# A change to a kernel

A Trainium2 kernel in Tile for eight cores. Each change is traced through the code before it is run; then its result is given, and at the end why.

## The inputs

From the reference program:

~~~python
D_MODEL = 2048
BATCH = 1
SEQ = 512
DEPTH = 1
D_MIX = D_MODEL
ATT_WIDTH = D_MIX // 2
ATT_HEADS = 16
ATT_HEAD_DIM = ATT_WIDTH // ATT_HEADS
DILATED_PATTERNS = ((128, 1), (512, 4), (2048, 16))
GLA_WIDTH = D_MIX - ATT_WIDTH
GLA_HEADS = 4
GLA_KEY_WIDTH = GLA_WIDTH // 2
GLA_DK = GLA_KEY_WIDTH // GLA_HEADS
GLA_DV = GLA_WIDTH // GLA_HEADS
GLA_GATE_RANK = 16
GLA_GATE_NORM = 16.0
GLA_CHUNK = 64
REL_BUCKETS = 32
REL_MAX_DIST = 1024
EPS = 1e-6
NEG_INF = -1e30
PROJ_SIZES = (ATT_WIDTH, ATT_WIDTH, ATT_WIDTH, ATT_WIDTH,
              GLA_KEY_WIDTH, GLA_KEY_WIDTH, GLA_WIDTH, GLA_WIDTH,
              GLA_GATE_RANK, GLA_GATE_RANK)
PROJ_COLS = int(sum(PROJ_SIZES))
PROJ_SPLITS = [int(s) for s in np.cumsum(PROJ_SIZES)[:-1]]
kernel_name = "hybrid_dilated_attn_gla_block"
_drawn_inputs = setup_float32
def setup_float32(seed: int = 0) -> dict:
    key = jax.random.key(0)
    ks = jax.random.split(key, 14)
    f32 = jnp.float32
    x = jax.random.normal(ks[0], (BATCH, SEQ, D_MODEL), f32)
    c = jax.random.normal(ks[1], (BATCH, D_MODEL), f32)
    w_cond = jax.random.normal(ks[2], (DEPTH, D_MODEL, 3 * D_MODEL), f32) * (0.5 * D_MODEL ** -0.5)
    b_cond = jax.random.normal(ks[3], (DEPTH, 3 * D_MODEL), f32) * 0.02
    w_in = jax.random.normal(ks[4], (DEPTH, D_MODEL, PROJ_COLS), f32) * (D_MODEL ** -0.5)
    gla_gate_up_fwd = jax.random.normal(ks[5], (DEPTH, GLA_GATE_RANK, GLA_KEY_WIDTH), f32) * (GLA_GATE_RANK ** -0.5)
    gla_gate_bias_fwd = jax.random.normal(ks[6], (DEPTH, GLA_KEY_WIDTH), f32) * 0.01
    gla_gate_up_bwd = jax.random.normal(ks[7], (DEPTH, GLA_GATE_RANK, GLA_KEY_WIDTH), f32) * (GLA_GATE_RANK ** -0.5)
    gla_gate_bias_bwd = jax.random.normal(ks[8], (DEPTH, GLA_KEY_WIDTH), f32) * 0.01
    gla_norm_gain = 1.0 + 0.02 * jax.random.normal(ks[9], (DEPTH, GLA_WIDTH), f32)
    rel_bias = jax.random.normal(ks[10], (REL_BUCKETS, ATT_HEADS), f32) * 0.5
    w_out = jax.random.normal(ks[11], (DEPTH, D_MIX, D_MODEL), f32) * (D_MIX ** -0.5)
    final_gain = 1.0 + 0.02 * jax.random.normal(ks[12], (D_MODEL,), f32)
    return {"x": x, "c": c, "w_cond": w_cond, "b_cond": b_cond, "w_in": w_in,
            "gla_gate_up_fwd": gla_gate_up_fwd, "gla_gate_bias_fwd": gla_gate_bias_fwd,
            "gla_gate_up_bwd": gla_gate_up_bwd, "gla_gate_bias_bwd": gla_gate_bias_bwd,
            "gla_norm_gain": gla_norm_gain, "rel_bias": rel_bias, "w_out": w_out,
            "final_gain": final_gain}
def setup_float32(seed=0):
    import zlib
    import numpy as np
    out = dict(_drawn_inputs(seed))
    spreads = {}
    factors = {'b_cond': 3.817,
     'gla_gate_up_fwd': 3.991,
     'gla_gate_bias_fwd': 49.709,
     'gla_gate_up_bwd': 3.325,
     'gla_gate_bias_bwd': 42.043,
     'gla_norm_gain': 29.018,
     'rel_bias': 5.499,
     'final_gain': 8.358}
    for name, (base, spread) in spreads.items():
        noise = np.random.default_rng([zlib.crc32(name.encode()), seed]).standard_normal(out[name].shape)
        drawn = base * np.exp(spread * noise) if base else spread * noise
        out[name] = __import__('jax').numpy.asarray(drawn.astype(out[name].dtype))
    for name, factor in factors.items():
        out[name] = (out[name] * factor).astype(out[name].dtype)
    return out
def setup_inputs():
    return {k: jnp.asarray(v).astype(jnp.bfloat16) for k, v in setup_float32(0).items()}
~~~

## The kernel

This version passes the check below.

~~~python
import numpy as np
import ml_dtypes
from concourse import mybir
import concourse.bass as bass
from concourse.libnrt import PhysicalAddress, get_dma_mask_from_physical, logical_to_physical_core_id
BF = mybir.dt.bfloat16
F32 = mybir.dt.float32
U16 = mybir.dt.uint16
ACT = mybir.ActivationFunctionType
ALU = mybir.AluOpType
GROUP = [list(range(8))]
EPS = 1e-6
def input_shard_spec():
    return {}
def _bucket(rel):
    n = np.abs(rel)
    large = 8 + (np.log(np.maximum(n, 1) / 8) / np.log(1024 / 8) * 8).astype(np.int32)
    large = np.minimum(large, 15)
    return np.where(rel > 0, 16, 0) + np.where(n < 8, n, large)
def _constants():
    delta = np.arange(1024) - 511
    bucket = _bucket(delta)
    onehot = np.zeros((35, 1024), np.float32)
    onehot[bucket, np.arange(1024)] = 1.0
    count = (np.abs(delta) <= 64).astype(np.int32)
    count += (delta % 4 == 0) & (np.abs(delta) <= 256)
    count += delta % 16 == 0
    logc = np.where(count > 0, np.log(np.maximum(count, 1)), -1e30).astype(np.float32)
    rest = logc.copy()
    for r in range(32, 35):
        onehot[r] = rest.astype(ml_dtypes.bfloat16).astype(np.float32)
        rest = np.where(count > 0, rest - onehot[r], 0).astype(np.float32)
    j = np.arange(128)[:, None]
    i = np.arange(128)[None, :]
    bf = ml_dtypes.bfloat16
    tri = np.stack([np.eye(128), np.eye(128)[::-1], j <= i, j >= i, (j - i) % 64 == 0], axis=1).astype(bf)
    return onehot.astype(bf), tri
def kernel(tc, ins, outs):
    nc = tc.nc
    onehot_d, tri_d = [nc.inline_tensor(a, name=n) for a, n in zip(_constants(), ("onehot", "tri"))]
    fdram = nc.dram_tensor("fdram", [2, 1024], F32)
    x = ins["x"][0]
    wc = ins["w_cond"][0].rearrange("(p j) n -> p j n", j=16)
    wi = ins["w_in"][0].rearrange("(k p) n -> p k n", p=128)
    wo_d = ins["w_out"][0].rearrange("(k p) n -> p k n", p=128)
    out = outs[0][0]
    pid = nc.sync.partition_id()
    pidg = nc.gpsimd.partition_id()
    nc.scalar.preload_act_table_set("natural_log_exp_and_others")
    def after(a, b, kind=mybir.DependencyClass.Sync):
        tc.add_manual_dep(a.ins, b.ins.name, mybir.DependencyInfo(kind, mybir.DependencyReason.DATA), reason="pace")
    def order(a, b):
        after(a, b, mybir.DependencyClass.NoSync)
    with tc.sbuf_pool(name="sb", bufs=1) as sb, tc.psum_pool(name="ps", bufs=2) as ps:
        def T(shape, dt, name, bufs=1, tag=None):
            return sb.tile(shape, dt, name=name, bufs=bufs, tag=tag or name)
        def acc(shape, name):
            return ps.tile(shape, F32, name=name, tag="acc", bufs=4)
        def sps(shape, name):
            return ps.tile(shape, F32, name=name, tag="s", bufs=2)
        def trp(shape, name):
            return ps.tile(shape, BF, name=name, tag="tr", bufs=2)
        xab = [T([128, 2, 8, 2, 2, 64], BF, f"xab{i}", tag=f"xab{i}") for i in range(2)]
        mod = T([128, 8, 4], F32, "mod")
        wlrg = T([128, 8, 64], BF, "wlrg")
        ssg = T([128, 4], F32, "ssg")
        gvt = T([128, 4, 128], BF, "gvt")
        ggt = T([128, 4, 128], BF, "ggt")
        aall = [T([128, 8, 128], BF, f"aall{b}") for b in range(4)]
        zall = [T([128, 8, 130], F32, f"zall{b}") for b in range(4)]
        x1 = T([128, 1024], BF, "x1")
        nc.sync.dma_start(out=x1[:], in_=x[bass.ds(pid * 64, 64), :].rearrange("t (h f) -> h t f", h=2))
        tri = T([128, 5, 128], BF, "tri")
        nc.scalar.dma_start(out=tri[:], in_=tri_d[:, :, :])
        ident, flip = tri[:, 0, :], tri[:, 1, :]
        cT = T([128, 16], BF, "cT")
        nc.scalar.dma_start(out=cT[:], in_=ins["c"][0].rearrange("(p j) -> p j", j=16))
        onehot = T([35, 1024], BF, "onehot")
        nc.scalar.dma_start(out=onehot[:], in_=onehot_d[:, :])
        wlr = T([128, 64], BF, "wlr")
        wT1 = T([128, 16, 256], BF, "wT1")
        wlrp = T([128, 16, 128], BF, "wlrp")
        nc.gpsimd.memset(wlrp[:], 0.0)
        wcs = T([128, 16, 512], BF, "wcs", tag="big")
        for js in (slice(0, 4), slice(4, 8), slice(8, 12), slice(12, 14), slice(14, 16)):
            for lo, off in ((256, 0), (0, 2048)):
                nc.sync.dma_start(out=wcs[:, js, lo:lo + 256], in_=wc[:, js, bass.ds(pid * 256 + off, 256)])
        brow = T([1, 2, 256], BF, "brow")
        nc.gpsimd.dma_start(out=brow[:], in_=ins["b_cond"][0:1].rearrange("o (t n) -> o t n", t=3)[:, 0:2, bass.ds(pidg * 256, 256)])
        rel = T([35, 2], BF, "rel")
        nc.vector.memset(rel[:], 1.0)
        nc.gpsimd.dma_start(out=rel[0:32, :], in_=ins["rel_bias"][:, bass.ds(pidg * 2, 2)])
        nc.gpsimd.dma_start(out=wlr[:].rearrange("p (j n) -> p j n", j=2), in_=wi[:, bass.ds(pidg * 2, 2), 7168:7200])
        up = T([128, 2, 128], BF, "up")
        nc.vector.memset(up[:], 0.0)
        ones = T([1, 1], BF, "ones")
        nc.vector.memset(ones[:], 1.0)
        one128 = T([128, 128], BF, "one128")
        nc.vector.memset(one128[:], 1.0)
        zero4 = T([128, 4], BF, "zero4")
        nc.vector.memset(zero4[:], 0.0)
        nc.vector.memset(zero4[:, 0:2], 1.0)
        epst = T([128, 1], F32, "epst")
        nc.vector.memset(epst[:], EPS)
        lns = T([128, 1], F32, "lns")
        nc.vector.memset(lns[:], float(np.log(128.0 ** -0.5)))
        nhalf = T([128, 4], F32, "nhalf")
        nc.vector.memset(nhalf[:], -0.5)
        lrT = T([128, 512], BF, "lrT")
        aq = [T([128, 512], BF, f"aq{h}") for h in range(2)]
        lr1 = T([128, 64], BF, "lr1")
        nc.vector.memset(lr1[:], 0.0)
        nc.vector.memset(lr1[32:33, :], 1.0)
        pair = T([128, 128], F32, "pair")
        nc.vector.tensor_copy(pair[:], tri[:, 4, :])
        ce = T([128, 16], F32, "ce")
        nc.scalar.activation(ce[:], cT[:], ACT.Exp, scale=-1.0)
        nc.vector.tensor_scalar_add(ce[:], ce[:], 1.0)
        nc.vector.reciprocal(ce[:], ce[:])
        sc = T([128, 16], BF, "sc")
        nc.vector.tensor_mul(sc[:], ce[:], cT[:])
        sq = T([128, 1024], BF, "sq")
        ssx = T([128, 1], F32, "ssx")
        rx = T([128, 1], F32, "rx")
        nc.scalar.activation(sq[:], x1[:], ACT.Square, accum_out=ssx[:])
        pss = sps([128, 1], "pss")
        nc.tensor.matmul(pss[:], pair[:], ssx[:], start=True, stop=True)
        nc.scalar.activation(rx[:], pss[:], ACT.Ln, bias=epst[:], scale=1.0 / 2048)
        nc.scalar.activation(rx[:], rx[:], ACT.Exp, scale=-0.5)
        xn = T([128, 1024], BF, "xn")
        nc.vector.tensor_scalar(xn[:], x1[:], rx[:], None, ALU.mult)
        xT1 = [T([128, 4, 128], BF, f"xT1{i}") for i in range(2)]
        for i in range(2):
            tp = trp([128, 4, 128], "tp")
            for j in range(4):
                itp = nc.tensor.transpose(tp[:, j, :], xn[:, (4 * i + j) * 128:(4 * i + j + 1) * 128], ident)
            if i == 0:
                nc.vector.tensor_copy(xT1[i][:], tp[:])
            else:
                nc.scalar.copy(xT1[i][:], tp[:])
        gq = T([128, 512], BF, "gq")
        gk = T([128, 512], BF, "gk")
        gall = T([128, 8, 512], BF, "gall")
        shared = [t[:] for t in (*xab, mod, wlrg, lrT, gvt, ggt, gq, gk, ssg, gall, *aall, *zall)]
        with tc.collective(replica_groups=GROUP, shared_outs=shared, sems=22) as cc:
            sems = iter(cc.sems)
            def send(dst, srct):
                sem = next(sems)
                n = cc.remote_dma_broadcast_einops(dst, srct, remote_sem=sem, repeat="R p f -> S p R f")
                return lambda: cc.wait_inc(sem, n, acquire=[dst])
            def chip(arm):
                rank = arm.logical % 8
                return rank, [PhysicalAddress.from_phys(logical_to_physical_core_id(arm.logical - rank + r, 0)) for r in range(8)]
            def to(arm, pa):
                return dict(pid=pa.pnc, routing_id=pa.rid, dma_engine_mask=get_dma_mask_from_physical(arm.pa.phys, pa.phys))
            def arms():
                for arm in tc.SwitchCoreId([mybir.EngineType.Pool], n=128):
                    rank, pas = chip(arm)
                    def put(r, dst, src_, sem):
                        cc.remote_dma(dst, src_, remote_sem=sem, **to(arm, pas[r]))
                        return get_dma_mask_from_physical(arm.pa.phys, pas[r].phys).bit_count()
                    yield rank, pas, put
            def send_root(dst, srct):
                sem = next(sems)
                for rank, pas, put in arms():
                    put(0, dst[:, rank, :], srct, sem)
                    if rank == 0:
                        n = sum(get_dma_mask_from_physical(p.phys, pas[0].phys).bit_count() for p in pas)
                        cc.wait_inc(sem, n, acquire=[dst])
            def gather_x(i, q, k=None):
                if k is not None:
                    return send(xab[i][:, q, :, k].rearrange("p r b c -> p r (b c)"), xT1[i][:, 2 * q + k, :])
                return send(xab[i][:, q].rearrange("p r a b c -> p r (a b c)"), xT1[i][:, 2 * q:2 * q + 2, :].rearrange("p a b -> p (a b)"))
            rx = [gather_x(0, 0)]
            pm = sps([128, 4], "pm")
            order(nc.tensor.matmul(pm[:], ident, zero4[:], start=True, stop=False, skip_group_check=True), itp)
            bro = [brow[:, 1, 0:128], brow[:, 1, 128:256], brow[:, 0, 0:128], brow[:, 0, 128:256]]
            for n in range(4):
                nc.tensor.matmul(pm[:, n:n + 1], bro[n], ones[:], start=False, stop=False, skip_group_check=True)
            for j in range(16):
                for n in range(4):
                    ipm = nc.tensor.matmul(pm[:, n:n + 1], wcs[:, j, n * 128:(n + 1) * 128], sc[:, j:j + 1],
                                     start=False, stop=(j == 15 and n == 3), skip_group_check=True)
                if j == 7:
                    ipm7 = ipm
            mod1 = T([128, 4], F32, "mod1")
            modi = nc.vector.tensor_copy(mod1[:], pm[:])
            rmod = send(mod[:], mod1[:])
            rx.append(gather_x(0, 1))
            fss = []
            for hf in range(2):
                cols = slice(hf * 512, (hf + 1) * 512)
                pf = sps([2, 512], "pf")
                ipf = nc.tensor.matmul(pf[:], rel[:], onehot[:, cols], start=True, stop=True)
                order(ipf, ipm)
                fs = T([2, 512], F32, "fs", tag="sbt", bufs=2)
                ifs = nc.scalar.copy(fs[:], pf[:])
                fss.append(fs)
                if hf == 0:
                    ifs0 = ifs
            rx.append(gather_x(1, 0))
            after(cc.last_trigger, ifs)
            for hf in range(2):
                order(nc.gpsimd.dma_start(out=fdram[:, hf * 512:(hf + 1) * 512], in_=fss[hf][:]), cc.last_trigger)
            gn = T([128, 1], BF, "gn")
            ign = nc.gpsimd.dma_start(out=gn[:], in_=ins["gla_norm_gain"][0, bass.ds(pidg * 128, 128)].unsqueeze(1))
            order(ign, cc.last_trigger)
            for k in range(2):
                rx.append(gather_x(1, 1, k))
                order(cc.last_trigger, ign)
            hcol = (pidg // 2) * 128
            order(nc.gpsimd.dma_start(out=up[0:16, 0, :], in_=ins["gla_gate_up_fwd"][0, :, bass.ds(hcol, 128)]), cc.last_trigger)
            order(nc.gpsimd.dma_start(out=up[16:32, 1, :], in_=ins["gla_gate_up_bwd"][0, :, bass.ds(hcol, 128)]), cc.last_trigger)
            order(nc.gpsimd.dma_start(out=up[32:33, 0, :], in_=ins["gla_gate_bias_fwd"][0:1, bass.ds(hcol, 128)]), cc.last_trigger)
            iup = nc.gpsimd.dma_start(out=up[32:33, 1, :], in_=ins["gla_gate_bias_bwd"][0:1, bass.ds(hcol, 128)])
            order(iup, cc.last_trigger)
            rwlr = send(wlrg[:], wlr[:])
            order(cc.last_trigger, ign)
            rx[0]()
            rmod()
            for r in rx[1:]:
                r()
            def wload(name, off, gate=None):
                w = T([128, 16, 128], BF, name, tag="w", bufs=3)
                i = nc.sync.dma_start(out=w[:], in_=wi[:, :, bass.ds(off, 128)])
                if gate is not None:
                    after(i, gate)
                return w
            wi2 = ins["w_in"][0].rearrange("(h k p) n -> p h k n", p=128, h=2)
            wT1h = wT1[:].rearrange("p (h k) n -> p h k n", h=2)
            for lo, hi, gates in ((0, 2, (ipm7, ipm)), (2, 4, (ipm, ipm)), (4, 6, (ipm, ipm)), (6, 8, (ipm, ipm))):
                for h in range(2):
                    i = nc.sync.dma_start(out=wT1h[:, h, lo:hi, 0:256], in_=wi2[:, h, lo:hi, bass.ds((pid // 2) * 256 + (pid % 2) * 1024 + 5120, 256)])
                    after(i, gates[h])
            w2 = T([128, 2, 16, 128], BF, "w2", tag="xab1")
            wav, wag = w2[:, 0], w2[:, 1]
            KORDER = [q * 2 + h * 8 + k for q in range(3) for h in range(2) for k in range(2)] + [6, 7, 14, 15]
            hT = T([128, 16, 512], BF, "hT")
            for n, kt in enumerate(KORDER):
                src_ = xab[(kt % 8) // 4][:, (kt % 4) // 2, :, kt % 2, kt // 8, :]
                dst = hT[:, kt, :].rearrange("p (r t) -> p r t", r=8)
                s1, s2 = mod[:, kt // 2, kt % 2:kt % 2 + 1], mod[:, kt // 2, 2 + kt % 2:3 + kt % 2]
                if n in (2, 5, 8, 11):
                    nc.scalar.activation(dst, src_, ACT.Identity, bias=s2, scale=s1)
                else:
                    ihT = nc.vector.tensor_scalar(dst, src_, s1, s2, ALU.mult, ALU.add)
            wt = T([128, 512], BF, "wt")
            nc.vector.memset(wt[:], 0.0)
            for t in aq:
                order(nc.vector.memset(t[:], 0.0), ihT)
            wf = acc([128, 512], "wf")
            for n in range(2):
                iwf = nc.tensor.matmul(wf[:], wt[:, 0:128], wt[:], start=(n == 0), stop=(n == 1))
                order(iwf, ipf)
            pT1 = [acc([128, 256], "pT1") for _ in range(4)]
            plr = sps([128, 64], "plr")
            rwlr()
            nc.scalar.copy(wlrp[:, :, 0:32], wlrg[:].rearrange("p r (j n) -> p (r j) n", j=2))
            for n, kt in enumerate(KORDER):
                for b in range(4):
                    iT1 = nc.tensor.matmul(pT1[b][:], hT[:, kt, b * 128:(b + 1) * 128], wT1[:, kt, :], start=(n == 0), stop=(n == 15))
                    if n == 0 and b == 0:
                        order(iT1, iwf)
                    if n == 4 and b == 0:
                        iT4 = iT1
            hown = T([128, 16, 64], BF, "hown")
            hTh, hoh = [t[:].rearrange("p (h k) n -> p h k n", h=2) for t in (hT, hown)]
            for ks in (slice(0, 6), slice(6, 8)):
                order(nc.gpsimd.tensor_copy(hoh[:, :, ks, :], hTh[:, :, ks, bass.ds(pidg * 64, 64)]), iup)
            for n, kt in enumerate(KORDER):
                iplr = nc.tensor.matmul(plr[:], wlrp[:, kt, :], hown[:, kt, :], start=(n == 0), stop=(n == 15))
                if n == 0:
                    order(iplr, iT1)
            iT1 = iplr
            wg1 = T([128, 16, 128], BF, "wg1", tag="w", bufs=3)
            for q in range(2):
                for h in range(2):
                    ks = slice(8 * h + 4 * q, 8 * h + 4 * q + 4)
                    i = nc.sync.dma_start(out=wg1[:, ks, :], in_=wi[:, ks, bass.ds((pid % 2) * 512 + (pid // 2) * 128 + 4096, 128)])
                    after(i, iT4)
            K = tc.keep_in_program_order
            ev = T([128, 2, 4, 128], BF, "ev")
            ilr = K(nc.vector.tensor_copy(lr1[0:32, :], plr[0:32, :]))
            waq = T([128, 16, 128], BF, "waq", tag="w", bufs=3)
            for h, gate in ((0, ihT), (1, ilr)):
                for q in range(2):
                    ks = slice(8 * q + 4 * h, 8 * q + 4 * h + 4)
                    after(nc.sync.dma_start(out=waq[:, ks, :], in_=wi[:, ks, bass.ds(pid * 128, 128)]), gate)
            rlr = send(lrT[:].rearrange("p (r t) -> p r t", r=8), lr1[:])
            rlr()
            for b in range(4):
                iev = K(nc.scalar.copy(ev[:, :, b, :], pT1[b][:, 0:256].rearrange("p (s f) -> p s f", s=2)))
            wak = wload("wak", pid * 128 + 1024, iev)
            sv, sg = next(sems), next(sems)
            for rank, pas, put in arms():
                t, sem = (ggt, sg) if rank % 2 else (gvt, sv)
                for half in range(2):
                    put(rank - rank % 2 + half, t[:], ev[:, half], sem)
            cc.wait_inc(sv, 16, acquire=[gvt[:]])
            cc.wait_inc(sg, 16, acquire=[ggt[:]])
            def part(w, p, lo, hi, cols=slice(0, 512)):
                for n in range(lo, hi):
                    kt = KORDER[n]
                    i = K(nc.tensor.matmul(p[:], w[:, kt, :], hT[:, kt, cols], start=(n == 0), stop=(n == 15)))
                    if n == 0:
                        order(i, iT1)
            pg = sps([128, 512], "pg")
            part(wg1, pg, 0, 8)
            pzs = []
            for d in range(2):
                pz = acc([128, 512], "pz")
                K(nc.tensor.matmul(pz[:], up[:, d, :], lrT[:], start=True, stop=True))
                u = T([128, 512], F32, "u", bufs=2)
                K(nc.scalar.activation(u[:], pz[:], ACT.Abs))
                K(nc.scalar.activation(u[:], u[:], ACT.Exp, scale=-1.0))
                K(nc.scalar.activation(u[:], u[:], ACT.Ln, bias=1.0))
                pzs.append((pz, u))
            part(wg1, pg, 8, 16)
            gqk1 = T([128, 512], BF, "gqk1")
            igqk = K(nc.scalar.copy(gqk1[:], pg[:]))
            sq_sem, sk_sem = next(sems), next(sems)
            for rank, pas, put in arms():
                t, sem = (gk, sk_sem) if rank % 2 else (gq, sq_sem)
                for half in range(2):
                    put(rank - rank % 2 + half, t[:], gqk1[:], sem)
            cc.wait_inc(sq_sem, 16, acquire=[gq[:]])
            cc.wait_inc(sk_sem, 16, acquire=[gk[:]])
            M = T([128, 2, 896], F32, "M", tag="xab0")
            iM = K(nc.gpsimd.dma_start(out=M[:], in_=bass.AP(fdram, 0, [[1, 128], [1024, 2], [1, 896]])))
            after(iM, igqk)
            for t in zall:
                K(nc.gpsimd.memset(t[:], 0.0))
            for h, gate in ((0, iev), (1, igqk)):
                after(nc.sync.dma_start(out=w2[:, 0, 8 * h:8 * h + 8, :], in_=wi[:, 8 * h:8 * h + 8, bass.ds(pid * 128 + 2048, 128)]), gate)
            pq = acc([128, 512], "pq")
            part(waq, pq, 0, 16)
            fac = {}
            for d in range(2):
                pz, u = pzs[d]
                g = T([128, 512], F32, "g", bufs=2)
                K(nc.vector.scalar_tensor_tensor(g[:], pz[:], 0.0, u[:], ALU.min, ALU.subtract))
                cs = T([128, 513], F32, f"cs{d}")
                nc.vector.memset(cs[:, 0:1], 0.0)
                K(nc.vector.tensor_tensor_scan(cs[:, 1:513], g[:], g[:], 0.0, ALU.add, ALU.bypass))
                C = cs[:, 1:513] if d == 0 else cs[:, 0:512]
                m = T([128, 4], F32, f"m{d}")
                K(nc.vector.tensor_copy(m[:], cs[:, 64:512:128]))
                D = T([128, 4, 128], F32, "D", bufs=2)
                K(nc.vector.tensor_tensor(D[:], C.rearrange("p (c i) -> p c i", c=4), m[:].unsqueeze(2).to_broadcast([128, 4, 128]), ALU.subtract))
                sq_ = 1.0 / 16 if d == 0 else -1.0 / 16
                fq = T([128, 512], BF, f"fq{d}")
                fk = T([128, 512], BF, f"fk{d}")
                ifk = K(nc.scalar.activation(fk[:], D[:].rearrange("p c i -> p (c i)"), ACT.Exp, scale=-sq_))
                K(nc.scalar.activation(fq[:], D[:].rearrange("p c i -> p (c i)"), ACT.Exp, scale=sq_, bias=lns[:]))
                dm = T([128, 3], F32, f"dm{d}")
                K(nc.vector.tensor_tensor(dm[:], m[:, 1:4], m[:, 0:3], ALU.subtract))
                f = T([128, 3], F32, f"f{d}")
                ifac = K(nc.scalar.activation(f[:], dm[:], ACT.Exp, scale=1.0 / 16))
                if d == 0:
                    ifac0 = ifk
                fac[d] = (fq, fk, f)
            pqr = pq[:].rearrange("p (b t) -> p b t", b=4)[:, :, ::-1]
            iaq = K(nc.scalar.activation(aq[0][0:64, :].rearrange("p (b t) -> p b t", b=4), pqr[0:64], ACT.Copy, scale=0.125))
            wg = T([128, 16, 256], BF, "wg")
            after(nc.sync.dma_start(out=wg[:], in_=wc[:, :, bass.ds(pid * 256 + 4096, 256)]), ifac0)
            bg = T([128, 2], BF, "bg")
            for n in range(2):
                after(nc.sync.dma_start(out=bg[:, n:n + 1], in_=ins["b_cond"][0, bass.ds(pid * 256 + 4096 + n * 128, 128)].unsqueeze(1)), ifac0)
            pk = sps([128, 512], "pk")
            ak = T([128, 512], BF, "ak")
            wo = T([128, 16, 256], BF, "wo", tag="wT1")
            after(nc.sync.dma_start(out=wo[:, 8:16, :], in_=wo_d[:, 8:16, bass.ds(pid * 256, 256)]), iaq)
            for lo in (0, 8):
                after(nc.sync.dma_start(out=wag[:, lo:lo + 4, :], in_=wi[:, lo:lo + 4, bass.ds(pid * 128 + 3072, 128)]), iaq)
            big2 = T([128, 8192], BF, "big2", tag="big")
            PTall = big2[:, 0:4096].rearrange("p (u k t) -> p u k t", u=8, k=4)
            av = T([128, 4, 128], BF, "av")
            sag = T([128, 512], F32, "sag")
            sgg = T([128, 4, 128], F32, "sgg")
            sps_, dens, rds, PTs, Ps = {}, {}, {}, {}, {}
            def S(u):
                b, h = divmod(u, 2)
                sps_[u] = sps([128, 512], "s")
                K(nc.tensor.matmul(sps_[u][:], aq[h][:, b * 128:(b + 1) * 128], ak[:], start=True, stop=True))
            sbts = {}
            def Xv(u):
                b, h = divmod(u, 2)
                if h == 0:
                    dens[b] = T([128, 2], F32, "den", bufs=4)
                sbt = T([128, 512], F32, "sbt", bufs=2)
                nm = T([128, 1], F32, "nm", bufs=4)
                K(nc.vector.tensor_tensor_reduce(sbt[:], sps_[u][:], M[:, h, 384 - 128 * b:896 - 128 * b], -1.0, 3e38, ALU.add, ALU.min, accum_out=nm[:]))
                sbts[u] = sbt, nm
            def Xa(u):
                b, h = divmod(u, 2)
                sbt, nm = sbts[u]
                Ps[u] = T([128, 512], BF, "P", bufs=2)
                K(nc.scalar.activation(Ps[u][:], sbt[:], ACT.Exp, bias=nm[:], scale=-1.0, accum_out=dens[b][:, h:h + 1]))
            def X(u):
                Xv(u)
                Xa(u)
            def PTr(u, eng):
                b, h = divmod(u, 2)
                ptp = trp([128, 512], "ptp")
                for k in range(4):
                    K(nc.tensor.transpose(ptp[:, k * 128:(k + 1) * 128], Ps[u][:, k * 128:(k + 1) * 128], ident))
                PTs[u] = PTall[:, u]
                dst = PTs[u].rearrange("p a b -> p (a b)")
                K(nc.vector.tensor_copy(dst, ptp[:]) if eng == 0 else nc.scalar.copy(dst, ptp[:]))
                if h == 1:
                    rds[b] = T([128, 2], F32, "rd", bufs=4)
                    K(nc.vector.reciprocal(rds[b][:], dens[b][:]))
            def gate_tanh(p):
                th = T([128, 256], F32, "th", bufs=2)
                K(nc.scalar.activation(th[:], p[:], ACT.Tanh, scale=0.5))
                return th
            def gate_mul(p, th, dst):
                K(nc.vector.scalar_tensor_tensor(dst, th[:], 1.0, p[:], ALU.add, ALU.mult))
            pvs = {}
            def vproj(b, lo=0, hi=16):
                if lo == 0:
                    pvs[b] = acc([128, 128], "pT2")
                p = pvs[b]
                for n in range(lo, hi):
                    kt = KORDER[n]
                    K(nc.tensor.matmul(p[:], hT[:, kt, b * 128:(b + 1) * 128], wav[:, kt, :], start=(n == 0), stop=(n == 15)))
                if hi == 16:
                    K(nc.scalar.activation(av[:, b, :], p[:], ACT.Copy, scale=0.5))
            qts, atts, Ss, st1 = {}, {}, {}, {}
            kts = {}
            def gla_scale():
                for d in range(2):
                    kts[d] = T([128, 512], BF, f"kt{d}")
                    K(nc.vector.tensor_mul(kts[d][:], gk[:], fac[d][1][:]))
                for d in range(2):
                    qts[d] = T([128, 512], BF, f"qt{d}")
                    K(nc.vector.tensor_mul(qts[d][:], gq[:], fac[d][0][:]))
            def gla_kk(d):
                seq = [0, 1, 2] if d == 0 else [3, 2, 1]
                pt = trp([128, 4, 128], "pt")
                for c in seq:
                    K(nc.tensor.transpose(pt[:, c, :], kts[d][:, c * 128:(c + 1) * 128], ident))
                kk = T([128, 4, 128], BF, f"kk{d}")
                lo = min(seq)
                K(nc.scalar.copy(kk[:, lo:lo + 3, :], pt[:, lo:lo + 3, :]))
                st1[d] = (kk, seq)
            def gla_att(d):
                pa = acc([128, 4, 128], "pa")
                for c in range(4):
                    cc_ = slice(c * 128, (c + 1) * 128)
                    K(nc.tensor.matmul(pa[:, c, :], kts[d][:, cc_], qts[d][:, cc_], start=True, stop=True))
                atts[d] = T([128, 4, 128], BF, f"att{d}")
                K(nc.vector.scalar_tensor_tensor(atts[d][:], pa[:], 3e38, tri[:, 2 + d:3 + d, :].to_broadcast([128, 4, 128]), ALU.min, ALU.mult))
            pkvs = {}
            def gla_kv(d):
                kk, seq = st1[d]
                pkvs[d] = acc([128, 4, 128], "pkv")
                for c in seq:
                    K(nc.tensor.matmul(pkvs[d][:, c, :], kk[:, c, :], gvt[:, c, :], start=True, stop=True))
            def gla_states():
                for d in range(2):
                    Ss[d] = T([128, 4, 128], BF, f"S{d}")
                U = [None, None]
                for n in range(3):
                    for d in range(2):
                        (kk, seq), f, pkv = st1[d], fac[d][2], pkvs[d]
                        c = seq[n]
                        fi, tgt = (c, c + 1) if d == 0 else (c - 1, c - 1)
                        if n == 0:
                            Un = T([128, 128], F32, "U", bufs=4)
                            K(nc.vector.tensor_copy(Un[:], pkv[:, c, :]))
                        else:
                            cp = seq[n - 1]
                            fp = cp if d == 0 else cp - 1
                            Un = T([128, 128], F32, "U", bufs=4)
                            K(nc.vector.scalar_tensor_tensor(Un[:], U[d], f[:, fp:fp + 1], pkv[:, c, :], ALU.mult, ALU.add))
                        U[d] = Un[:]
                        K(nc.scalar.activation(Ss[d][:, tgt, :], U[d], ACT.Copy, scale=f[:, fi:fi + 1]))
            gla_scale()
            K(nc.vector.tensor_scalar(aq[1][64:128, :].rearrange("p (b t) -> p b t", b=4), pqr[64:128], 0.125, None, ALU.mult))
            part(wak, pk, 0, 9)
            gla_kk(0)
            gla_kk(1)
            gla_att(0)
            part(wak, pk, 9, 12)
            gla_att(1)
            dmt = T([128, 1], F32, "dmt")
            K(nc.scalar.activation(dmt[:], epst[:], ACT.Tanh))
            thg = T([128, 512], F32, "thg", tag="u", bufs=2)
            K(nc.scalar.activation(thg[:], ggt[:].rearrange("p b f -> p (b f)"), ACT.Tanh, scale=0.5))
            part(wak, pk, 12, 16)
            K(nc.scalar.copy(ak[:], pk[:]))
            gla_kv(0)
            gla_kv(1)
            gla_states()
            def gate_column():
                pgc = acc([128, 2], "pgc")
                K(nc.tensor.matmul(pgc[:], ident, zero4[:, 2:4], start=True, stop=False, skip_group_check=True))
                for j in range(16):
                    for n in range(2):
                        K(nc.tensor.matmul(pgc[:, n:n + 1], wg[:, j, n * 128:(n + 1) * 128], sc[:, j:j + 1],
                                           start=False, stop=(j == 15 and n == 1), skip_group_check=True))
                gc = T([128, 2], F32, "gc")
                K(nc.vector.tensor_tensor(gc[:], pgc[:], bg[:], ALU.add))
                gh = T([128, 4], BF, "gh")
                K(nc.vector.tensor_copy(gh[:, 0:2], gc[:]))
                K(nc.vector.tensor_tensor(gh[:, 2:4], gc[:], gh[:, 0:2], ALU.subtract))
                dg = T([128, 4, 128], BF, "dg")
                K(nc.vector.tensor_tensor(dg[:], tri[:, 0:1, :].to_broadcast([128, 4, 128]), gh[:].unsqueeze(2).to_broadcast([128, 4, 128]), ALU.mult))
                return dg
            def gate_rows(dg):
                pgate = acc([128, 256], "pgate")
                for i in range(2):
                    K(nc.tensor.matmul(pgate[:], one128[:], dg[:, 2 * i:2 * i + 2, :].rearrange("p a f -> p (a f)"), start=(i == 0), stop=(i == 1)))
                K(nc.scalar.copy(gate[:], pgate[:]))
            gate = T([128, 256], F32, "gate")
            def fold(eng, kts):
                for kt in kts:
                    K(eng.tensor_tensor(wo[:, kt, :], wo[:, kt, :], gate[:], ALU.mult))
            vproj(0)
            S(0)
            S(1)
            X(0)
            X(1)
            K(nc.vector.scalar_tensor_tensor(sgg[:].rearrange("p b f -> p (b f)"), thg[:], 1.0, ggt[:].rearrange("p b f -> p (b f)"), ALU.add, ALU.mult))
            vproj(1)
            o_ps = acc([128, 4, 128], "o_ps")
            for c in range(4):
                ops = [(atts[0][:, c, :], gvt[:, c, :]), (atts[1][:, c, :], gvt[:, c, :])]
                if c > 0:
                    ops.append((qts[0][:, c * 128:(c + 1) * 128], Ss[0][:, c, :]))
                if c < 3:
                    ops.append((qts[1][:, c * 128:(c + 1) * 128], Ss[1][:, c, :]))
                for n, (l, r) in enumerate(ops):
                    K(nc.tensor.matmul(o_ps[:, c, :], l, r, start=(n == 0), stop=(n == len(ops) - 1)))
            ssg1 = T([128, 4], F32, "ssg1")
            for c in range(4):
                junk = T([128, 128], BF, "junk", bufs=2)
                ijunk = K(nc.scalar.activation(junk[:], o_ps[:, c, :], ACT.Square, accum_out=ssg1[:, c:c + 1]))
            ss_sem = next(sems)
            for rank, pas, put in arms():
                put(rank ^ 1, ssg[:], ssg1[:], ss_sem)
            cc.wait_inc(ss_sem, 16, acquire=[ssg[:]])
            after(nc.sync.dma_start(out=wo[:, 0:8, :], in_=wo_d[:, 0:8, bass.ds(pid * 256, 256)]), ijunk)
            for lo in (4, 12):
                after(nc.sync.dma_start(out=wag[:, lo:lo + 4, :], in_=wi[:, lo:lo + 4, bass.ds(pid * 128 + 3072, 128)]), ijunk)
            xs = T([128, 4, 256], BF, "xs")
            after(nc.sync.dma_start(out=xs[:], in_=x.rearrange("(b p) d -> p b d", p=128)[:, :, bass.ds(pid * 256, 256)]), ijunk)
            fg = T([128, 256], BF, "fg")
            after(nc.sync.dma_start(out=fg[:], in_=ins["final_gain"][bass.ds(pid * 256, 256)].unsqueeze(0).to_broadcast([128, 256])), ijunk)
            S(2)
            X(2)
            dg = gate_column()
            PTr(0, 0)
            vproj(2)
            S(3)
            PTr(1, 0)
            gate_rows(dg)
            X(3)
            vg = T([128, 4], F32, "vg")
            K(nc.vector.tensor_tensor(vg[:], ssg[:], ssg1[:], ALU.add))
            K(nc.vector.tensor_scalar(vg[:], vg[:], 4.0 / 256, 4.0 * EPS, ALU.mult, ALU.add))
            rg = T([128, 4], F32, "rg")
            K(nc.gpsimd.tensor_tensor(rg[:], vg[:], nhalf[:], ALU.pow))
            fold(nc.gpsimd, range(8, 14))
            S(4)
            PTr(2, 1)
            X(4)
            vproj(3)
            S(5)
            PTr(3, 0)
            pag = [acc([128, 256], "pag") for _ in range(2)]
            part(wag, pag[0], 0, 6, slice(0, 256))
            gf = T([128, 4, 128], BF, "gf")
            for c in range(4):
                K(nc.vector.scalar_tensor_tensor(gf[:, c, :], o_ps[:, c, :], rg[:, c:c + 1], sgg[:, c, :], ALU.mult, ALU.mult))
            X(5)
            S(6)
            PTr(4, 1)
            part(wag, pag[0], 6, 8, slice(0, 256))
            ptg = trp([128, 512], "ptg")
            for c in range(4):
                K(nc.tensor.transpose(ptg[:, c * 128:(c + 1) * 128], gf[:, c, :], ident))
            gT = T([128, 512], BF, "gT")
            K(nc.vector.tensor_scalar(gT[:], ptg[:], gn[:], None, ALU.mult))
            wgall = send(gall[:], gT[:])
            K(cc.last_trigger)
            wgall()
            fold(nc.gpsimd, [14, 15, 0, 1, 2, 3, 7])
            X(6)
            part(wag, pag[0], 8, 13, slice(0, 256))
            S(7)
            part(wag, pag[0], 13, 16, slice(0, 256))
            PTr(5, 0)
            Xv(7)
            th = gate_tanh(pag[0])
            Xa(7)
            gate_mul(pag[0], th, sag[:, 0:256])
            part(wag, pag[1], 0, 6, slice(256, 512))
            PTr(6, 1)
            def attn(b):
                a = T([128, 2, 64], BF, "a", bufs=2)
                oa = sps([128, 2, 64], "oa")
                for h in range(2):
                    for k in range(4):
                        K(nc.tensor.matmul(oa[:, h, :], PTs[2 * b + h][:, k, :], av[:, k, h * 64:h * 64 + 64], start=(k == 0), stop=(k == 3)))
                K(nc.vector.tensor_tensor(a[:], oa[:], rds[b][:].unsqueeze(2).to_broadcast([128, 2, 64]), ALU.mult))
                return a
            def attn_out(b, a):
                pta = sps([128, 128], "pta")
                K(nc.tensor.matmul(pta[:], a[:].rearrange("p h e -> p (h e)"), flip, start=True, stop=True))
                aT = T([128, 128], BF, "aT", bufs=2)
                K(nc.vector.tensor_tensor(aT[:], pta[:], sag[:, b * 128:(b + 1) * 128], ALU.mult))
                w = send(aall[b][:], aT[:])
                K(cc.last_trigger)
                w()
            a0 = attn(0)
            a1 = attn(1)
            part(wag, pag[1], 6, 9, slice(256, 512))
            PTr(7, 0)
            attn_out(0, a0)
            attn_out(1, a1)
            fold(nc.vector, range(4, 6))
            part(wag, pag[1], 9, 16, slice(256, 512))
            gate_mul(pag[1], gate_tanh(pag[1]), sag[:, 256:512])
            a2 = attn(2)
            a3 = attn(3)
            fold(nc.vector, range(6, 7))
            py = {}
            def y_g(b, h=0, halves=1):
                w = 256 // halves
                py.setdefault(b, [acc([128, w], "py") for _ in range(halves)])
                p, cols = py[b][h], slice(h * w, (h + 1) * w)
                for kt in range(8):
                    K(nc.tensor.matmul(p[:], gall[:, kt, b * 128:(b + 1) * 128], wo[:, 8 + kt, cols], start=(kt == 0), stop=False))
            zs = {}
            def y_a(b, h=0):
                halves = len(py[b])
                w = 256 // halves
                if h == 0:
                    zs[b] = T([128, 130], F32, "z", bufs=4)
                    if halves == 1:
                        nc.gpsimd.memset(zs[b][:, 129:130], 0.0)
                z, p = zs[b], py[b][h]
                cols = slice(h * w, (h + 1) * w)
                for kt in range(8):
                    K(nc.tensor.matmul(p[:], aall[b][:, kt, :], wo[:, kt, cols], start=False, stop=(kt == 7)))
                junk2 = T([128, 256], BF, "junk2", bufs=2)
                y = T([128, 256], F32, "y", bufs=2)
                K(nc.vector.tensor_tensor(y[:, 0:w], p[:], xs[:, b, cols], ALU.add))
                K(nc.vector.tensor_tensor(z[:, 0:128].bitcast(BF)[:, cols], y[:, 0:w], fg[:, cols], ALU.mult))
                isq = K(nc.scalar.activation(junk2[:, 0:w], y[:, 0:w], ACT.Square, accum_out=z[:, 128 + h:129 + h]))
                if h == halves - 1:
                    send_root(zall[b], z[:])
                return isq
            rrs, ots = {}, {}
            sts, rrs, ots = {}, {}, {}
            def total(b):
                sts[b] = T([128, 1], F32, "st", bufs=4)
                K(nc.vector.tensor_reduce(sts[b][:], zall[b][:, :, 128:130], axis=mybir.AxisListType.XY, op=ALU.add))
                rrs[b] = T([128, 1], F32, "rr", bufs=4)
                K(nc.scalar.activation(rrs[b][:], sts[b][:], ACT.Ln, bias=epst[:], scale=1.0 / 2048))
                K(nc.scalar.activation(rrs[b][:], rrs[b][:], ACT.Exp, scale=-0.5))
            def invert(b):
                ots[b] = T([128, 8, 256], BF, "ot", tag="w", bufs=3)[:]
            def rescale(b, lo, hi, eng=nc.vector, gate=None):
                src_, dst = zall[b][:, lo:hi, 0:128].bitcast(BF), ots[b][:, lo:hi, :]
                if eng is nc.vector:
                    K(eng.tensor_scalar(dst, src_, rrs[b][:], None, ALU.mult))
                elif eng is nc.gpsimd:
                    K(eng.tensor_tensor(dst, src_, rrs[b][:].unsqueeze(2).to_broadcast([128, hi - lo, 256]), ALU.mult))
                else:
                    K(eng.activation(dst, src_, ACT.Copy, scale=rrs[b][:]))
                queue = nc.scalar if b == 3 and eng is nc.scalar else nc.sync
                i = queue.dma_start(out=out[b * 128:(b + 1) * 128, lo * 256:hi * 256], in_=dst.rearrange("p a f -> p (a f)"))
                if gate is not None:
                    after(i, gate)
            K(nc.scalar.preload_act_table_set("natural_log_exp_and_others"))
            y_g(0)
            attn_out(2, a2)
            attn_out(3, a3)
            y_a(0)
            y_g(1)
            y_a(1)
            y_g(2)
            total(0)
            invert(0)
            rescale(0, 0, 4)
            rescale(0, 4, 6, nc.scalar)
            rescale(0, 6, 8, nc.gpsimd)
            y_a(2)
            total(1)
            y_g(3, 0, 2)
            y_a(3, 0)
            invert(1)
            rescale(1, 0, 2)
            y_g(3, 1, 2)
            y_a(3, 1)
            rescale(1, 2, 6)
            rescale(1, 6, 8, nc.scalar)
            total(2)
            invert(2)
            rescale(2, 0, 4)
            rescale(2, 6, 8, nc.scalar)
            total(3)
            rescale(2, 4, 6)
            invert(3)
            rescale(3, 0, 2)
            rescale(3, 6, 8, nc.scalar)
            rescale(3, 2, 6)
~~~

## The check

Each version is built for the chip and then run in the instruction-level simulator with its race detector on. The run must end, and the outputs must be finite and agree with the reference within bounds. A version can fail by a data race, a semaphore race, a deadlock, NaN or inf, wrong values, a read of memory that it has not written, or a refusal by the build. The simulator fills memory that was never written with NaN and refuses most reads of bytes that still belong to an earlier tile. Tile gives a tile its slot at its first write; tiles of one tag take their slots in the order in which the code first writes them, while other ready work may be reordered; a deadlock over slots is found when the kernel is built. The race detector takes semaphore waits and drains, with what follows from them, as order. Queue order serves between TensorE's matmuls and transposes, except in the row-tile case below; on another engine it does not order a compute instruction's write after an earlier compute instruction's read, whatever the distance. It also counts as data races, when nothing orders them, two engines on one PSUM bank and 32-partition quadrant, reads included; two matmuls from different row tiles of one tiling mode into one bank and quadrant; and two Pool instructions in which different Q7 cores both read or both write the same 16 partitions, the cores being counted from each operand's start partition. A wait on an engine's compute instruction covers its earlier compute instructions. Most reads of SBUF or PSUM bytes last written under another tensor's name are refused, padding included.

## Change 1, to the kernel above

~~~diff
--- before.py
+++ after.py
@@ -282,12 +282,8 @@
             ev = T([128, 2, 4, 128], BF, "ev")
             ilr = K(nc.vector.tensor_copy(lr1[0:32, :], plr[0:32, :]))
             waq = T([128, 16, 128], BF, "waq", tag="w", bufs=3)
-            for h, gate in ((0, ihT), (1, ilr)):
-                for q in range(2):
-                    ks = slice(8 * q + 4 * h, 8 * q + 4 * h + 4)
-                    after(nc.sync.dma_start(out=waq[:, ks, :], in_=wi[:, ks, bass.ds(pid * 128, 128)]), gate)
-            rlr = send(lrT[:].rearrange("p (r t) -> p r t", r=8), lr1[:])
-            rlr()
+            for lo, gate in ((0, ihT), (8, ilr), (4, ilr), (12, ilr)):
+                after(nc.sync.dma_start(out=waq[:, lo:lo + 4, :], in_=wi[:, lo:lo + 4, bass.ds(pid * 128, 128)]), gate)
             for b in range(4):
                 iev = K(nc.scalar.copy(ev[:, :, b, :], pT1[b][:, 0:256].rearrange("p (s f) -> p s f", s=2)))
             wak = wload("wak", pid * 128 + 1024, iev)
@@ -627,32 +623,32 @@
             a3 = attn(3)
             fold(nc.vector, range(6, 7))
             py = {}
-            def y_g(b, h=0, halves=1):
-                w = 256 // halves
-                py.setdefault(b, [acc([128, w], "py") for _ in range(halves)])
-                p, cols = py[b][h], slice(h * w, (h + 1) * w)
+            WIDTHS = {3: ((0, 192), (192, 256))}
+            def y_g(b, h=0):
+                parts = WIDTHS.get(b, ((0, 256),))
+                if h == 0:
+                    py[b] = [acc([128, hi - lo], "py") for lo, hi in parts]
+                p, cols = py[b][h], slice(*parts[h])
                 for kt in range(8):
                     K(nc.tensor.matmul(p[:], gall[:, kt, b * 128:(b + 1) * 128], wo[:, 8 + kt, cols], start=(kt == 0), stop=False))
             zs = {}
             def y_a(b, h=0):
-                halves = len(py[b])
-                w = 256 // halves
+                parts = WIDTHS.get(b, ((0, 256),))
                 if h == 0:
                     zs[b] = T([128, 130], F32, "z", bufs=4)
-                    if halves == 1:
+                    if len(parts) == 1:
                         nc.gpsimd.memset(zs[b][:, 129:130], 0.0)
-                z, p = zs[b], py[b][h]
-                cols = slice(h * w, (h + 1) * w)
+                z, p, cols = zs[b], py[b][h], slice(*parts[h])
+                w = cols.stop - cols.start
                 for kt in range(8):
                     K(nc.tensor.matmul(p[:], aall[b][:, kt, :], wo[:, kt, cols], start=False, stop=(kt == 7)))
                 junk2 = T([128, 256], BF, "junk2", bufs=2)
                 y = T([128, 256], F32, "y", bufs=2)
                 K(nc.vector.tensor_tensor(y[:, 0:w], p[:], xs[:, b, cols], ALU.add))
                 K(nc.vector.tensor_tensor(z[:, 0:128].bitcast(BF)[:, cols], y[:, 0:w], fg[:, cols], ALU.mult))
-                isq = K(nc.scalar.activation(junk2[:, 0:w], y[:, 0:w], ACT.Square, accum_out=z[:, 128 + h:129 + h]))
-                if h == halves - 1:
+                K(nc.scalar.activation(junk2[:, 0:w], y[:, 0:w], ACT.Square, accum_out=z[:, 128 + h:129 + h]))
+                if h == len(parts) - 1:
                     send_root(zall[b], z[:])
-                return isq
             rrs, ots = {}, {}
             sts, rrs, ots = {}, {}, {}
             def total(b):
@@ -685,19 +681,19 @@
             y_g(2)
             total(0)
             invert(0)
-            rescale(0, 0, 4)
-            rescale(0, 4, 6, nc.scalar)
+            rescale(0, 0, 2, nc.scalar)
             rescale(0, 6, 8, nc.gpsimd)
             y_a(2)
+            rescale(0, 2, 6)
             total(1)
-            y_g(3, 0, 2)
+            y_g(3, 0)
             y_a(3, 0)
             invert(1)
+            y_g(3, 1)
+            y_a(3, 1)
             rescale(1, 0, 2)
-            y_g(3, 1, 2)
-            y_a(3, 1)
+            rescale(1, 6, 8, nc.scalar)
             rescale(1, 2, 6)
-            rescale(1, 6, 8, nc.scalar)
             total(2)
             invert(2)
             rescale(2, 0, 4)
~~~

### Trace

**Step 1. The hunks in order.**
- Hunk 1 recuts the four `waq` loads (tag "w", `bufs=3`) and their gates. It also deletes `rlr = send(lrT[:]..., lr1[:])` and `rlr()`, touching `lrT`, `lr1` and one entry of `sems=22`.
- Hunk 2 replaces `halves` with `WIDTHS = {3: ((0, 192), (192, 256))}`. Row block 3 is split 192/64 where it was 128/128. It touches the `py` PSUM tiles (tag "acc", 4 slots), `z`, `y`, `junk2`, and the return value of `y_a`.
- Hunk 3 recuts `rescale(0, ...)`, moves one of its parts after `y_a(2)`, and moves `rescale(1, ...)` behind `y_a(3, 1)`. It touches `ot` tiles (tag "w") and the output DMAs.

**Step 2. The `waq` loads.** The loop takes `lo` = 0 (gate `ihT`), then 8, 4 and 12 (gate `ilr`). The slices are 0:4, 8:12, 4:8 and 12:16, so all 16 k-tiles are loaded once. Each source is `wi[:, lo:lo + 4, bass.ds(pid * 128, 128)]`, the same columns as before, with matching shape [128, 4, 128].

Could the later gate on 8:12 close a cycle? `ilr` is `nc.vector.tensor_copy(lr1[0:32, :], plr[0:32, :])`. It needs `plr`, hence `wlrp` and `hown`, and neither depends on `waq`. In tag "w" the first writes run `wg1`, `waq`, `wak`: three tiles for three slots. No cycle appears, and the readers in `part(waq, pq, 0, 16)` see the DMAs through data dependencies.

**Step 3. The deleted send: who writes `lrT` now?** Every line that names it:
- `lrT = T([128, 512], BF, "lrT")` allocates.
- `shared = [t[:] for t in (*xab, mod, wlrg, lrT, ...)]` lists it for the collective.
- `send(lrT[:].rearrange("p (r t) -> p r t", r=8), lr1[:])` was the only writer: eight cores each broadcast a [128, 64] block `lr1`, and the eight blocks fill 512 columns. This line is gone.
- `K(nc.tensor.matmul(pz[:], up[:, d, :], lrT[:], start=True, stop=True))` reads it, for d = 0 and d = 1. This line is still there.

Could another name fill those bytes? The vector memsets before the collective cover `up`, `ones`, `one128`, `zero4`, `epst`, `lns`, `nhalf` and `lr1`; later ones cover `wt` and `aq`. `lrT` has its own tag with one buffer, so no tile of the same tag writes there. Listing it in `shared` makes it a landing place for remote data; no printed line puts bytes into it.

Could another core fill it? All cores build the same code, and the remaining sends target `xab`, `mod`, `wlrg`, `gvt`, `ggt`, `gk`, `gq`, `ssg`, `gall`, `aall` and `zall`. None names `lrT`. The suspicion therefore runs through to a failure: both `pz` matmuls take all 512 columns of a moving operand that was never written.

**Step 4. Is the read harmless?** `up` is zero outside rows 0–15 / 16–31 and row 32. Zero weights do not clean a NaN, and rows 0–32 carry live weights anyway, so every `pz` element is NaN if the unwritten bytes are filled as the check states.

Then `u` is made by `Abs`, `Exp` and `Ln` from `pz`, `g` takes `pz` and `u`, and `tensor_tensor_scan` carries `g` along. `fq`, `fk` and `f` are exponentials of it. They multiply `gq` and `gk` in `gla_scale`, so the whole GLA branch hangs on these bytes. There is no legitimate value for it to find: the bias row is also meant to arrive through `lrT`, from `nc.vector.memset(lr1[32:33, :], 1.0)`.

**Step 5. The wait and semaphore that went with it.** `rlr()` was the `cc.wait_inc` on `lrT`; it goes with its send, so no wait is left without increments. Uses of `sems` were 6 for the gathers and `rmod`, 1 `rwlr`, 1 `rlr`, 2 for `sv, sg`, 2 for `sq_sem, sk_sem`, 1 `ss_sem`, 1 `gall`, 4 `aall` and 4 `zall`, making 22. Now 21 are drawn.

`next(sems)` never runs out, and every core draws in the same order, so the shift by one is the same on all cores. Whether the builder objects to one idle semaphore or an unfilled shared output is not in the printed lines.

**Step 6. The 192/64 split.** `y_g(3, 0)` creates `py[3]` with tiles [128, 192] and [128, 64] in fp32, 768 and 256 bytes per partition, each within a 2 KiB bank. The Trainium skill's PSUM page allows one matmul output up to one bank.

Trip h = 0: `cols` = 0:192, `w` = 192, and the accumulator goes to `z[:, 128:129]`. Trip h = 1: `cols` = 192:256, `w` = 64, and it goes to `z[:, 129:130]`. The bitcast of `z[:, 0:128]` gives 256 BF columns, filled exactly by the two trips, so the send reads no unwritten column.

For b = 0..2 `len(parts) == 1`, the memset of column 129 stays, and `send_root` fires at h = 0. For b = 3 it fires at h = 1. Could the second `y_g(3, 1)` remake `py[3]`? `if h == 0:` bars it. No shown caller uses the dropped return of `y_a`.

**Step 7. The rescale order.** Block 0 covers 0:2 on scalar, 6:8 on gpsimd and 2:6 on vector: complete and disjoint, and all after `total(0)`. Block 1 covers 0:2, 6:8 and 2:6, likewise complete, after `total(1)`.

The engine branches are unchanged; the gpsimd one reads and writes SBUF only. Slots of "w": `ot` 0, 1, 2 and 3 in order, and `ot` 3 needs `ot` 0's DMAs finished. The last of these belongs to `rescale(0, 2, 6)`, written well before `invert(3)`. Moving block 1 behind `y_a(3, 1)` makes nothing wait on a later instruction, since `y_a(3, 1)` needs `aall[3]` and `wo`, not `ot`.

**Step 8. Weighing.** Hunks 2 and 3 and the `waq` recut close. The lost `lrT` exchange does not: the `pz` matmuls read a tile with no writer, on every schedule and every core. The first forbidden event is that read; NaN through `pz` would follow from it, so the report could instead name NaN. A build complaint about the unfilled tile is a lesser possibility. The forecast is a failure by a read of never-written memory.

Verdict before the run: it reads memory that it has not written, or goes out of bounds (chance of passing: 2 in 100).

### Result

The version read memory that it had not written, or went out of bounds.

~~~text
concourse.bass_interp.WorkerFailure: Worker process crashed during simulation: 1 (exit code 1), 3 (exit code 1), 4 (exit code 1), 6 (exit code 1), 7 (exit code 1), 8 (exit code 1)
Worker 1 raised RuntimeError: Attempt to read data for sbuf tensor lrT_164 (id: 38) accessed memory that's uninitialized
(The other workers' errors are in this exception's `raised`, and on stderr.)
~~~

## Trying a fix

Step 3 found this fault. The message names tensor `lrT_164` on worker 1: the `pz` matmuls read `lrT[:]`, whose only writer, the `send` from `lr1`, hunk 1 deleted. A repair must restore that send and its `rlr()` wait, after `ilr` and before the `ev` copies, where both stood.

~~~diff
--- before.py
+++ after.py
@@ -285,4 +285,6 @@
             for lo, gate in ((0, ihT), (8, ilr), (4, ilr), (12, ilr)):
                 after(nc.sync.dma_start(out=waq[:, lo:lo + 4, :], in_=wi[:, lo:lo + 4, bass.ds(pid * 128, 128)]), gate)
+            rlr = send(lrT[:].rearrange("p (r t) -> p r t", r=8), lr1[:])
+            rlr()
             for b in range(4):
                 iev = K(nc.scalar.copy(ev[:, :, b, :], pT1[b][:, 0:256].rearrange("p (s f) -> p s f", s=2)))
~~~

Eight cores again push their 64 columns of `lr1`, filling all 512 of `lrT`, and `rlr()` holds the `pz` matmuls for the count. Semaphore draws return to 22, the number requested. The recut `waq` loads, the 192/64 split and the rescale order stay. The remaining risk is a fault in those parts that the first read hid; the trace found none. Chance of passing: 88 in 100.

The patched version passed the check.

The run confirms that the restored exchange cures the fault in the simulator; the patched version was not run on a chip. It adds no order beyond what the first kernel had and gives up only the deletion of the exchange; the other edits stay, untested singly. The try's "must restore", tied to "before the `ev` copies", is too strict: the data is needed before the `pz` matmuls, so a place between those copies and the `pz` loop is another candidate.

## Why change 1 failed

An ordinary matmul may not read an operand that was never written; the rule comes from the message and the stated check. Before the change, the exchange filled the tile, and the count declared by `rlr()` held its later readers.

A chip would be harmed as well (not run): the code shows the gate projections, including the bias row that `lr1[32:33, :]` carries as ones, computed from whatever the SBUF bytes held.

The trace in hindsight. The forecast was right, and step 3 decided it. Step 3's memset lists are incomplete: "cover `up`, `ones`, `one128`, `zero4`, `epst`, `lns`, `nhalf` and `lr1`" omits `rel`, and "later ones cover `wt` and `aq`" omits `cs`; neither writes `lrT`, so the finding stands. Step 1's "recuts the four `waq` loads" is wrong about the slices: the four slices and their order are those of the first kernel, and only the gate of 8:12 moves, from `ihT` to `ilr`. Step 1 and step 7 also say that `rescale(1, ...)` or block 1 moves behind `y_a(3, 1)`: `rescale(1, 2, 6)` and `rescale(1, 6, 8, nc.scalar)` stood behind it already, so only `rescale(1, 0, 2)` moves there, and the other two swap places. Step 4's "They multiply `gq` and `gk` in `gla_scale`" is true of `fq` and `fk` only: `f` is used in `gla_states`, as a factor on `U` and as the scale of the copies into `Ss`, and that is still in the GLA branch. Step 5's total recounts to 22, leaving 21 drawn.

The first result settles that the build accepted the idle semaphore and the unfilled shared tile, which step 5 left open, and that the read was reported before any NaN, which step 8 left open. The patched version keeps the other edits, so its pass supports steps 2, 6 and 7 in the simulator.

To carry over. When a change removes a collective send, search every remaining read of the send's destination and name its writer; a place in the list of shared outputs does not fill a tile.
